# A change to a kernel

A Trainium2 kernel in raw Bass. Each change is traced through the code before it is run; then its result is given, and at the end why.

## The inputs

From the reference program:

~~~python
D_MODEL = 1024
BATCH = 1
SEQ = 1024
DEPTH = 1
DEC_BATCH = 8
DEC_SEQ = 4
PAST_LEN = 2048
PAGE_SIZE = 128
RW_HEADS = 8
RW_HEAD_DIM = 64
RW_WIDTH = RW_HEADS * RW_HEAD_DIM
DECAY_LORA = 64
A_LORA = 64
GATE_LORA = 128
RW_PROJ = 3 * RW_WIDTH + DECAY_LORA + A_LORA + GATE_LORA
RW_SPLITS = (RW_WIDTH, 2 * RW_WIDTH, 3 * RW_WIDTH, 3 * RW_WIDTH + DECAY_LORA, 3 * RW_WIDTH + DECAY_LORA + A_LORA)
LNX_EPS = 64e-5
MLA_HEADS = 8
QK_NOPE = 64
QK_ROPE = 32
V_DIM = 64
Q_LORA = 384
KV_LORA = 256
MLA_WIDTH = MLA_HEADS * V_DIM
MLA_PROJ = Q_LORA + KV_LORA + QK_ROPE
MLA_SCALE = (QK_NOPE + QK_ROPE) ** -0.5
ROPE_THETA = 10000.0
Q_BLOCK = 128
IN_PROJ = MLA_PROJ + RW_PROJ
MIX_WIDTH = RW_WIDTH + MLA_WIDTH
N_MEM = 256
MEM_HEADS = 4
MEM_HEAD_DIM = D_MODEL // MEM_HEADS
MEM_SCALE = MEM_HEAD_DIM ** -0.5
D_FF = 2816
CONV_W = 3
NORM_EPS = 1e-6
kernel_name = 'hymba_rwkv7_mla_memory_convffn_step'
~~~

The reference program's inputs, by name, type and shape:

~~~text
x_prompt: float32 [1, 1024, 1024]
x_sample: float32 [8, 4, 1024]
cache_mla_latent: float32 [1, 160, 128, 256]
cache_mla_krope: float32 [1, 160, 128, 32]
cache_mem_k: float32 [1, 8, 256, 4, 256]
cache_mem_v: float32 [1, 8, 256, 4, 256]
state_rwkv: float32 [1, 8, 8, 64, 64]
state_rwkv_shift: float32 [1, 8, 1792]
state_ffn_conv: float32 [1, 8, 2, 5632]
page_table: int32 [8, 16]
mem_prompt: float32 [1, 256, 1024]
g_mix: float32 [1, 1024]
w_in: float32 [1, 1024, 2464]
q_norm_g: float32 [1, 384]
kv_norm_g: float32 [1, 256]
w_uq: float32 [1, 384, 768]
w_ukv: float32 [1, 256, 1024]
g_mla_out: float32 [1, 512]
rw_mu: float32 [1, 1792]
rw_w0: float32 [1, 512]
rw_w2: float32 [1, 64, 512]
rw_a0: float32 [1, 512]
rw_a2: float32 [1, 64, 512]
rw_g2: float32 [1, 128, 512]
rw_k_k: float32 [1, 512]
rw_k_a: float32 [1, 512]
rw_r_k: float32 [1, 8, 64]
rw_lnx_g: float32 [1, 512]
rw_lnx_b: float32 [1, 512]
w_o: float32 [1, 1024, 1024]
g_mem_q: float32 [1, 1024]
g_mem_kv: float32 [1, 1024]
w_mq: float32 [1, 1024, 1024]
w_mk: float32 [1, 1024, 1024]
w_mv: float32 [1, 1024, 1024]
w_mo: float32 [1, 1024, 1024]
g_ffn: float32 [1, 1024]
w_up: float32 [1, 1024, 5632]
conv_w: float32 [1, 3, 5632]
conv_b: float32 [1, 5632]
w_down: float32 [1, 2816, 1024]
g_final: float32 [1024]
~~~

## The kernel

This version passes the check below. Parts that the changes do not touch are left out, as marked.

~~~python
from contextlib import ExitStack
import numpy as np
import concourse.bass as bass
from concourse import mybir
F32 = mybir.dt.float32
FR = mybir.dt.float32r
I32 = mybir.dt.int32
ALU = mybir.AluOpType
ACT = mybir.ActivationFunctionType
AX = mybir.AxisListType.X
P = 128
D = 1024
TP, NB, TSEQ = 1024, 8, 4
# ... lines 14 to 17 left out
NH, HD = 8, 64
NOPE, ROPE = 64, 32
QL, KVL = 384, 256
QK, KK = QL // P, KVL // P
# ... lines 22 to 24 left out
CH = 64
NCH = TP // CH
TR = TP + CH
PAST, PAGE = 2048, 128
NPG = PAST // PAGE
NM, MH, MD = 256, 4, 256
# ... lines 31 to 94 left out
class Chain:
    def __init__(self, eng, sem, base=0):
        self.eng, self.sem, self.n, self.base = eng, sem, 0, base
    def __call__(self, ins):
        ins.then_inc(self.sem, 1)
        self.n += 1
        self.eng.wait_ge(self.sem, self.base + self.n)
class K:
    def __init__(self, nc, ctx, io):
        self.nc, self.ctx, self.io = nc, ctx, io
        self.sems = []
        self.psum = ctx.enter_context(nc.psum_tensor("psum", [P, 8 * 512], F32))
        self.bank = [self.psum[:, i * 512:(i + 1) * 512] for i in range(8)]
    def sb(self, ctx, name, shape, dt=F32):
        return ctx.enter_context(self.nc.sbuf_tensor(name, shape, dt))
    def at(self, base, name, shape, dt=F32, words=0):
        return self.nc.alloc_sbuf_tensor_at(name, shape, dt, offset=base + 4 * words)
    def sem(self, name):
        self.sems.append(self.nc.alloc_semaphore(name=name))
        return self.sems[-1]
# ... lines 115 to 118 left out
    def debug(self, name, ap):
        d = self.io.get("dbg_" + name)
        if d is not None:
            sem = self.sem("dbg_" + name)
            with self.nc.Block() as block:
                @block.sync
                def _(sp):
                    sp.dma_start(d, ap).then_inc(sem, 16)
                    sp.wait_ge(sem, 16)
# ... lines 128 to 130 left out
    def mask(self, name, w=P, rows=P):
        return self.masks[0:rows, MK[name]:MK[name] + w]
def third(ap, n):
    return ap[:, n * C3:(n + 1) * C3]
def rms_stage(k, name, src, nk, gain, dst, eps_d, T_=T, cols=(C3, 3)):
    nc = k.nc
    cw, cn = cols
    sq_done, sum_done, rt_done, rc_done, sq_free = [k.sem(f"{name}_{s}") for s in ("sq", "sum", "rt", "rc", "sqfree")]
# ... lines 139 to 172 left out
def memory_keys_stage(k, name, w, nk, n_m, rhs, epilogue, engine="vector", cols=(C3, 3), m_of=None, after=None, ahead=2):
    nc = k.nc
    cw, cn = cols
    w_in = [k.sem(f"{name}_w{j}") for j in range(2)]
    made, taken = k.sem(f"{name}_made"), k.sem(f"{name}_taken")
    wv = w.rearrange("(k p) m -> p k m", p=P)
    m_of = m_of or (lambda m: m)
    with ExitStack() as ctx:
        slot = k.sb(ctx, f"{name}_slot", [P, 2, nk, P])
        with nc.Block() as block:
# ... lines 183 to 212 left out
            def take(eng):
                eng.sem_inc(taken, 2)
                def step(m, j):
                    for n in range(cn):
                        eng.wait_ge(made, cn * m + n + 1)
# ... lines 218 to 230 left out
class Norm:
    def __init__(self, k, name, src, gain, H, L, full, sq, acc, plain=(), src_wait=None, bank=5):
        self.bank = k.bank[bank:bank + 3]
        self.k, self.src, self.gain, self.H, self.L, self.full, self.sq, self.acc = k, src, gain, H, L, full, sq, acc
        self.plain, self.src_wait, self.n = plain, src_wait, len(src)
        self.S = {x: k.sem(f"{name}_{x}") for x in ("sq", "added", "sums", "root", "inv", "full", "high", "low",
                                                    "plain_high", "plain_low")}
    def act(self, act):
        k, S = self.k, self.S
        for t, ap in self.plain:
            act.activation(self.H[:, t, :], ap, ACT.Copy).then_inc(S["plain_high"], 1)
# ... lines 242 to 251 left out
        if self.H is not None:
            for n in range(3):
                for i in range(self.n):
                    act.wait_ge(S["full"], n * self.n + i + 1)
                    act.activation(third(self.H[:, i + len(self.plain), :], n), third(self.full[:, i + len(self.plain), :], n),
                                   ACT.Copy).then_inc(S["high"], 1)
    def pe(self, pe):
        k, S = self.k, self.S
        pe.wait_ge(S["added"], self.n - 1)
        for n in range(3):
            pe.matmul(self.bank[n][:, 0:C3], k.mask("ones"), third(self.acc, n), start=True, stop=True).then_inc(S["sums"], 1)
# ... lines 263 to 267 left out
        k, S, o = self.k, self.S, len(self.plain)
# ... lines 269 to 296 left out
    for kk in range(nk):
# ... lines 298 to 300 left out
def linear_stage(k, name, w, n_m, groups, H, L, engine="vector", norm=None, first=(), then=(), after=None, drain_wait=None):
    nc = k.nc
    w_in = [k.sem(f"{name}_w{j}") for j in range(2)]
    w_high, w_low, made, taken = [k.sem(f"{name}_{s}") for s in ("w_high", "w_low", "made", "taken")]
# ... lines 305 to 310 left out
    with ExitStack() as ctx:
        slot = k.sb(ctx, f"{name}_slot", [P, 2, DK * P])
        part = k.sb(ctx, f"{name}_part", [P, 2, 2, DK * P], FR)
        with nc.Block() as block:
            @block.sync
            def _(sp):
                for dst, src, sem in first:
                    sp.dma_start(dst, src).then_inc(sem, 16)
                for j in range(2):
                    sp.dma_start(slot[:, j], w[j]).then_inc(w_in[j], 16)
                for dst, src, sem in then:
                    sp.dma_start(dst, src).then_inc(sem, 16)
# ... lines 323 to 327 left out
            def _(pool):
                def divide(i, m, j, free=True):
# ... lines 330 to 332 left out
                    pool.tensor_tensor(part[:, j, 0], slot[:, j], k.mask("ones", 1).broadcast_to([P, D]), ALU.mult).then_inc(w_high, 1)
# ... lines 334 to 351 left out
            def drain(eng):
                eng.sem_inc(taken, 2)
                if drain_wait:
                    eng.wait_ge(*drain_wait)
                m0 = 0
                for count, ep in groups:
                    def step(m, j):
                        for n in range(3):
                            eng.wait_ge(made, 3 * (m0 + m) + n + 1)
# ... lines 361 to 383 left out
def load_stage(k):
    nc, io = k.nc, k.io
    s_load = k.sem("s_load")
# ... lines 387 to 392 left out
def proj_stage(k, H, L, x):
# ... lines 394 to 398 left out
    s_x = [k.sem(f"x0_{i}") for i in range(4)]
    s_rot, s_zero, s_kr = [k.sem(f"kr_{x}") for x in ("rot", "zero", "own")]
# ... lines 401 to 420 left out
TILES = TP // P
# ... lines 422 to 424 left out
def mla_prompt_stage(k, cq_low, qabs, qrope):
    nc, io = k.nc, k.io
    S = {n: k.sem(f"mp_{n}") for n in (
# ... lines 428 to 430 left out
    w_in = [k.sem(f"mp_w{j}") for j in range(2)]
    cq, lat = k.cqkv[:, 0:QK, :], k.cqkv[:, QK:QK + KK, :]
    B, QH, UKV = k.bank, NOPE + ROPE, 2 * HD
    with ExitStack() as ctx:
# ... lines 435 to 444 left out
        pT = k.sb(ctx, "mp_pT", [P, 2, T])
        ot = k.sb(ctx, "mp_ot", [P, TILES, 2 * HD])
        stat = k.sb(ctx, "mp_stat", [P, 4, TILES])
# ... lines 448 to 450 left out
        with nc.Block() as block:
            @block.sync
            def _(sp):
# ... lines 454 to 460 left out
                sp.wait_ge(nkv.S["full"], 3 * KK)
# ... lines 462 to 485 left out
            def _(pe):
                nkv.pe(pe)
                nq.pe(pe)
                def piece(h, j, p):
# ... lines 490 to 498 left out
                    elif p < 5:
                        n = p - 3
                        if n == 0:
                            pe.wait_ge(S["q_taken"], 3 * h + 3)
                            pe.wait_ge(S["qr_taken"], 3 * h + 3)
                            pe.wait_ge(nkv.S["full"], 3 * KK)
# ... lines 505 to 517 left out
                    elif p == 6:
                        pe.wait_ge(S["v_taken"], h + 1)
                        for kk in range(KK):
                            mm = pe.transpose(B[7][:, kk * P:(kk + 1) * P], ukv[:, j, kk, :], k.mask("ident"))
                        mm.then_inc(S["ukt_made"], 1)
                    else:
                        pe.wait_ge(S["ukt_taken"], h + 1)
                        for kk in range(KK):
# ... lines 526 to 528 left out
                def scores(h, j, i):
# ... lines 530 to 534 left out
                    mm = pe.matmul(B[2 * (i % 2) + i // 4][:, i % 4 * P:(i % 4 + 1) * P], k.mask("ident"), k.mask("causal"),
                                   start=False, stop=True, skip_group_check=True)
                    mm.then_inc(S["s_made"], 1)
                def transposes(h, i):
                    pe.wait_ge(S["e_done"], TILES * h + i + 1)
                    for g in range(GROUPS[i]):
                        n = GSUM[i] - GROUPS[i] + g
                        pe.wait_ge(S["t_taken"], NG * h + n + 1)
                        for t in range(4 * g, min(4 * g + 4, i + 1)):
                            mm = pe.transpose(B[4 + n % 2][:, (t % 4) * P:(t % 4 + 1) * P], pr[:, i % 2, t * P:(t + 1) * P],
                                              k.mask("ident"))
                        mm.then_inc(S["t_made"], 1)
                def values(h, j, i):
                    pe.wait_ge(S["t_taken"], NG * h + GSUM[i] + 2)
                    pe.wait_ge(S["o_taken"], TILES * h + i + 1)
                    for t in range(i + 1):
                        mm = pe.matmul(B[6][:, 0:HD], pT[:, i % 2, t * P:(t + 1) * P], v[:, j, t * HD:(t + 1) * HD],
                                       start=(t == 0), stop=(t == i))
                    mm.then_inc(S["o_made"], 1)
                def outputs(h, g):
                    pe.wait_ge(S["o_taken"], TILES * h + 4 * g + 5)
                    for t in range(4):
                        mm = pe.transpose(B[7][:, t * P:(t + 1) * P], ot[:, 4 * g + t, :], k.mask("ident"))
                    mm.then_inc(S["ot_made"], 1)
                def head(it, j, follows=True):
                    h = 2 * it + j
                    for i in range(TILES):
# ... lines 562 to 566 left out
                        if follows:
                            if i == 0:
                                pe.wait_ge(S["qabs_taken"], h + 1)
                                if j == 0:
                                    pe.wait_ge(S["ot_taken"], 2 * it + 1)
                            if i == 6 and j == 1:
                                pe.wait_ge(S["ot_taken"], 2 * it + 2)
                            piece(h + 1, 1 - j, i)
                        values(h, j, i)
                        if j == 1 and i == 5:
                            pe.wait_ge(S["v_taken"] if follows else S["qabs_taken"], h + 2 if follows else NH)
                            outputs(h, 0)
                        if j == 1 and i == 7:
                            pe.wait_ge(S["qabs_taken"], h + 2 if follows else NH)
                            if not follows:
                                pe.wait_ge(S["ot_taken"], 2 * it + 2)
# ... lines 583 to 589 left out
                with pe.Fori(0, NH // 2 - 1) as it:
                    head(it, 0)
                    head(it, 1)
                head(NH // 2 - 1, 0)
                head(NH // 2 - 1, 1, False)
            @block.scalar
            def _(act):
# ... lines 597 to 599 left out
                def exponential(h, i):
                    act.wait_ge(S["m_ready"], TILES * h + i + 1)
                    act.activation(pr[:, i % 2, 0:(i + 1) * P], k.psum[:, 1024 * (i % 2):1024 * (i % 2) + (i + 1) * P],
                                   ACT.Exp, bias=negm[:, i:i + 1], scale=SCALE,
                                   accum_out=rsum[:, i:i + 1]).then_inc(S["e_done"], 1)
                def copy_out(h, i):
                    for g in range(GROUPS[i]):
# ... lines 607 to 609 left out
                        act.activation(pT[:, i % 2, 512 * g:512 * g + w], B[4 + n % 2][:, 0:w], ACT.Copy)\
                           .then_inc(S["t_taken"], 1)
                def piece(h, j, p):
                    if p < 3:
                        act.wait_ge(S["q_made"], 3 * h + p + 1)
                        act.activation(third(qT[0:NOPE, j, :], p), B[7][0:NOPE, 0:C3], ACT.Copy).then_inc(S["q_taken"], 1)
                    elif p < 5:
                        n = p - 3
                        act.wait_ge(S["k_made"], 2 * h + n + 1)
                        act.activation(kT[0:NOPE, j, n * 512:(n + 1) * 512], B[7][0:NOPE, :], ACT.Copy)\
                           .then_inc(S["k_taken"], 1)
                    elif p == 5:
                        act.wait_ge(S["v_made"], h + 1)
                        act.activation(v[:, j, :], B[7], ACT.Copy).then_inc(S["v_taken"], 1)
                    elif p == 6:
                        act.wait_ge(S["ukt_made"], h + 1)
                        act.activation(ukT[:, j, :], B[7][0:HD, 0:KVL], ACT.Copy).then_inc(S["ukt_taken"], 1)
# ... lines 627 to 639 left out
                with act.Fori(0, NH // 2 - 1) as it:
                    head(it, 0)
                    head(it, 1)
                head(NH // 2 - 1, 0)
                head(NH // 2 - 1, 1, False)
            @block.vector
            def _(dve):
                nkv.dve(dve)
                nq.dve(dve)
                dve.sem_inc(S["o_taken"], 1)
                dve.sem_inc(S["ot_taken"], 1)
                for j in range(2):
                    dve.tensor_copy(kT[NOPE:QH, j, :], k.krope[64:96, 0:TP]).then_inc(S["kr_there"], 1)
                def maximum(h, i):
                    ps = k.psum[:, 1024 * (i % 2):1024 * (i % 2) + (i + 1) * P]
                    dve.wait_ge(S["s_made"], TILES * h + i + 1)
                    dve.reduce_max(mx[:, i:i + 1], ps, AX).then_inc(S["maxed"], 1)
                    dve.wait_ge(S["maxed"], TILES * h + i + 1)
                    dve.tensor_scalar(negm[:, i:i + 1], mx[:, i:i + 1], -SCALE, None, ALU.mult).then_inc(S["m_ready"], 1)
                def piece(h, j, p):
                    if p < 3:
                        n, c = 3 * h + p + 1, slice(p * C3, (p + 1) * C3)
# ... lines 662 to 671 left out
                    elif p == 7:
                        dve.wait_ge(S["qabs_made"], h + 1)
                        for kk in range(KK):
# ... lines 675 to 680 left out
                def head(it, j, follows=True):
                    h = 2 * it + j
                    for i in range(TILES):
                        dve.wait_ge(S["e_done"], TILES * h + i + 1)
                        dve.reciprocal(rinv[:, i:i + 1], rsum[:, i:i + 1]).then_inc(S["r_done"], 1)
# ... lines 686 to 691 left out
                        dve.wait_ge(S["o_made"], TILES * h + i + 1)
                        dve.wait_ge(S["r_done"], TILES * h + i + 1)
                        dve.tensor_scalar(ot[:, i, j * HD:(j + 1) * HD], B[6][:, 0:HD], rinv[:, i:i + 1], None, ALU.mult)\
                           .then_inc(S["o_taken"], 1)
                        if j == 1 and i in (5, 7):
                            g = (i - 5) // 2
                            dve.wait_ge(S["ot_made"], 2 * it + g + 1)
                            dve.tensor_copy(k.mla[:, bass.ds(it, 1), g * 512:(g + 1) * 512], B[7].unsqueeze(1))\
                               .then_inc(S["ot_taken"], 1)
                for p in range(8):
                    piece(0, 0, p)
                maximum(0, 0)
                maximum(0, 1)
                with dve.Fori(0, NH // 2 - 1) as it:
                    head(it, 0)
                    head(it, 1)
                head(NH // 2 - 1, 0)
                head(NH // 2 - 1, 1, False)
def mla_sample_stage(k, free_y, free_cq, qabs, qrope):
    nc, io = k.nc, k.io
    R = NH * TSEQ
    GP, LW, GC = 4, KVL + ROPE, 4 * PAGE
# ... lines 714 to 721 stand in the diff
    kT = k.at(free_cq, "ms_kT", [P, 2, KK, GC])
    krT = k.at(free_cq, "ms_krT", [ROPE, 2, GC], words=2 * KK * GC)
    with ExitStack() as ctx:
        pages = k.sb(ctx, "ms_pages", [1, NB * NPG], I32)
        keys = k.sb(ctx, "ms_keys", [P, 2, NPG, LW])
        kr0 = k.sb(ctx, "ms_kr0", [ROPE, TS])
        qb = k.sb(ctx, "ms_qb", [P, 2, KK, R])
        qrb = k.sb(ctx, "ms_qrb", [ROPE, 2, R])
        krn = k.sb(ctx, "ms_krn", [ROPE, 2, TSEQ])
        newT = k.sb(ctx, "ms_newT", [P, 2, KK, TSEQ])
# ... lines 732 to 742 stand in the diff
                step(2 * i + 1, 1, True)
# ... lines 744 to 759 stand in the diff
                for j in range(2):
                    eng.wait_ge(S["o_made"], 2 * i + j - 1)
                    load(2 * i + j, j)
        with nc.Block() as block:
# ... lines 764 to 780 stand in the diff
                        for kk in range(KK):
                            pe.transpose(B[2 * (g % 2) + kk][:, c], keys[:, j, pg, kk * P:(kk + 1) * P], k.mask("ident"))
                        mm = pe.transpose(B[4][0:ROPE, c], keys[:, j, pg, KVL:LW], k.mask("ident"))
                    mm.then_inc(S["t_made"], 1)
                def scores(b, j, g):
                    pe.wait_ge(S["q_there"], 4 * (b + 1))
                    pe.wait_ge(S["t_taken"], 3 * (NGP * b + g + 2))
                    pe.wait_ge(S["s_taken"], NGP * b + g + 1)
                    for kk in range(KK):
                        pe.matmul(B[5][0:R, :], qb[:, j, kk, :], kT[:, g % 2, kk, :], start=(kk == 0), stop=False)
                    pe.matmul(B[5][0:R, :], qrb[:, j, :], krT[:, g % 2, :], start=False, stop=True).then_inc(S["s_made"], 1)
                def new_tokens(b, j):
                    pe.wait_ge(S["ot_taken"], b + 1)
                    for kk in range(KK):
                        pe.matmul(new_sc, qb[:, j, kk, :], newT[:, j, kk, :], start=(kk == 0), stop=False)
                    pe.matmul(new_sc, qrb[:, j, :], krn[:, j, :], start=False, stop=True)
                    for kk in range(KK):
# ... lines 798 to 804 stand in the diff
                    mm.then_inc(S["pt_made"], 1)
                    pe.transpose(x_tr, sc[:, j, PAST:], k.mask("ident", R, R)).then_inc(S["x_made"], 1)
# ... lines 807 to 818 stand in the diff
                        scores(b - 1, 1 - j, NGP - 1)
                        new_tokens(b - 1, 1 - j)
                    transposes(b, j, 1)
                    scores(b, j, 0)
                    if before:
                        probabilities(b - 1, 1 - j)
                    transposes(b, j, 2)
# ... lines 826 to 831 stand in the diff
                    scores(b, j, NGP - 1)
# ... lines 833 to 838 stand in the diff
                pe.wait_ge(S["w"], 16 * KK)
                for h in range(NH):
                    for kk in range(KK):
                        mm = pe.matmul(B[h % 2][h % 2 * HD:(h % 2 + 1) * HD, h // 2 * TS:(h // 2 + 1) * TS],
                                       wuv[:, kk, h, :], olT[:, kk, h, :, :].rearrange("p b t -> p (b t)"),
                                       start=(kk == 0), stop=(kk == KK - 1))
                mm.then_inc(S["uv_made"], 1)
            @block.scalar
            def _(act):
                act.activation(kr0[:, :], k.krope[64:96, TP:T], ACT.Copy).then_inc(S["kr0"], 1)
                act.sem_inc(S["t_taken"], 3)
                act.sem_inc(S["ot_taken"], 1)
                act.wait_ge(S["kr0"], 1)
                def copy_keys(b, j, g):
                    act.wait_ge(S["t_made"], NGP * b + g + 1)
                    act.activation(krT[:, g % 2, :], B[4][0:ROPE, :], ACT.Copy).then_inc(S["t_taken"], 1)
                    for kk in range(KK):
                        act.activation(kT[:, g % 2, kk, :], B[2 * (g % 2) + kk], ACT.Copy).then_inc(S["t_taken"], 1)
                def exponential(b, j):
                    act.wait_ge(S["m_ready"], b + 1)
                    act.activation(sc[:, j, :], sc[:, j, :], ACT.Exp, bias=stat[:, 1:2], scale=SCALE, accum_out=stat[:, 2:3])\
                       .then_inc(S["e_done"], 1)
                def copy_probabilities(b):
# ... lines 862 to 871 stand in the diff
                                   ACT.Copy).then_inc(S["q_there"], 1)
                    act.activation(qrb[:, j, :], qrope[:, bass.ds(b, 1), :, :].rearrange("p b h t -> p (b h t)"),
                                   ACT.Copy).then_inc(S["q_there"], 1)
                    act.activation(krn[:, j, :], kr0[:, bass.ds(b * TSEQ, TSEQ)], ACT.Copy).then_inc(S["q_there"], 1)
                    act.activation(newT[:, j, :, :], lat[:, :, bass.ds(TP + b * TSEQ, TSEQ)], ACT.Copy)\
                       .then_inc(S["q_there"], 1)
                    copy_keys(b, j, 0)
                    copy_keys(b, j, 1)
                    if before:
                        exponential(b - 1, 1 - j)
                        copy_probabilities(b - 1)
                    copy_keys(b, j, 2)
                    if before:
                        copy_outputs(b - 1)
                    copy_keys(b, j, 3)
                def tail(b, j):
                    exponential(b, j)
                    copy_probabilities(b)
                    copy_outputs(b)
                batches(act, step, tail)
            @block.vector
            def _(dve):
                dve.sem_inc(S["s_taken"], 1)
                def scores(b, j, g):
                    dve.wait_ge(S["s_made"], NGP * b + g + 1)
                    dve.tensor_copy(sc[:, j, g * GC:(g + 1) * GC], B[5][0:R, :]).then_inc(S["s_copied"], 1)
                    dve.reduce_max(gmax[:, g:g + 1], B[5][0:R, :], AX).then_inc(S["s_taken"], 1)
                def maximum(b, j):
                    dve.wait_ge(S["n_made"], b + 1)
                    dve.tensor_tensor(sc[:, j, PAST:], new_sc, k.mask("new_causal", TSEQ, R), ALU.add).then_inc(S["n_masked"], 1)
                    dve.wait_ge(S["n_masked"], 2 * b + 1)
                    dve.reduce_max(gmax[:, NGP:], sc[:, j, PAST:], AX).then_inc(S["n_masked"], 1)
                    dve.wait_ge(S["n_masked"], 2 * b + 2)
                    dve.wait_ge(S["s_taken"], NGP * (b + 1) + 1)
                    dve.reduce_max(stat[:, 0:1], gmax[:, :], AX).then_inc(S["maxed"], 1)
                    dve.wait_ge(S["maxed"], b + 1)
                    dve.tensor_scalar(stat[:, 1:2], stat[:, 0:1], -SCALE, None, ALU.mult).then_inc(S["m_ready"], 1)
                    dve.tensor_copy(new[:, :], new_tr).then_inc(S["new_taken"], 1)
# ... lines 910 to 921 stand in the diff
                        maximum(b - 1, 1 - j)
                        divide(b - 1, 1 - j)
# ... lines 924 to 929 stand in the diff
                    scores(b, j, NGP - 1)
# ... lines 931 to 936 stand in the diff
                    dve.tensor_copy(k.mla[j * HD:(j + 1) * HD, :, TP:T],
                                    B[j][j * HD:(j + 1) * HD, 0:4 * TS].rearrange("p (h n) -> p h n", h=4))
def rwkv_prep_stage(k, c, a, kk, keep):
    nc, io, rw = k.nc, k.io, k.rw
    B = k.bank
    S = {n: k.sem(f"rp_{n}") for n in (
        "in", "w", "own", "zero", "last", "shifted", "half", "tanh", "z_made", "z_taken", "a_made", "a_taken", "kk", "sq", "ss_made",
        "root", "inv", "bc_made", "bc_taken", "out")}
    G = 4
    with ExitStack() as ctx:
        sh0 = k.sb(ctx, "rp_sh0", [P, RWK, NB])
        last = k.sb(ctx, "rp_last", [P, RWK, 1 + NB])
        tmp = k.sb(ctx, "rp_tmp", [P, 2, T])
        w2 = k.sb(ctx, "rp_w2", [P, 512])
        hb = k.sb(ctx, "rp_hb", [P, 2 * G])
        with nc.Block() as block:
            @block.sync
            def _(sp):
                sp.dma_start(sh0[:, :, :], io["shift0"]).then_inc(S["in"], 16)
                sp.dma_start(keep[:, :], io["keep"]).then_inc(S["in"], 16)
                sp.dma_start(w2[0:64, :], io["rw_w2"]).then_inc(S["w"], 16)
                sp.dma_start(w2[64:128, :], io["rw_a2"]).then_inc(S["w"], 16)
# ... lines 959 to 968 left out
            def _(pe):
# ... lines 970 to 983 left out
                for q in range(G):
                    pe.wait_ge(S["sq"], q + 1)
                    for n in range(3):
                        mm = pe.matmul(B[4 + n][32 * q:32 * q + 32, 0:C3], k.mask("pick", 32), third(tmp[:, q % 2, :], n),
# ... lines 988 to 1021 left out
            def _(dve):
# ... lines 1023 to 1025 left out
                dve.tensor_copy(last[:, :, 1:], rw[:, :, TP + TSEQ - 1:T:TSEQ]).then_inc(S["last"], 1)
                dve.wait_ge(S["last"], 2)
                order = [12] + [m for m in range(RWK) if m != 12]
                for n, m in enumerate(order):
# ... lines 1030 to 1032 left out
                    own(dve.tensor_tensor(t[:, TP:T:TSEQ], sh0[:, m, :], p[:, TP:T:TSEQ], ALU.subtract))
# ... lines 1034 to 1066 left out
def rwkv_chunk_stage(k, c, b, kk, keep):
    nc, io, rw = k.nc, k.io, k.rw
    B = k.bank
    S = {n: k.sem(f"rc_{n}") for n in (
        "masks", "zero", "prev", "exp", "bd", "a_made", "vt_made", "a_taken", "l_taken", "vt_taken",
        "kkt_taken", "lev_made", "n_taken", "t_taken", "mv_made", "mv_taken", "wt_made", "wt_taken", "sa_made", "sa_taken",
        "o_made", "o_taken", "st_made", "s1", "s_ready", "out",
        "ut_made", "ut_taken", "sb_zero", "sx_made", "sx_taken", "ex", "ns_made", "sum", "ns_done")}
    sb_in = [k.sem(f"rc_sb_in{j}") for j in range(2)]
    s_out = [k.sem(f"rc_s_out{j}") for j in range(2)]
    ps = k.psum[:, :].rearrange("p (b n) -> p b n", b=8)
    NT_, N_, TT_ = 0, 1, 2
    with ExitStack() as ctx:
# ... lines 1080 to 1092 left out
        def pe_common(pe, c_):
            pe.wait_ge(S["bd"], 10 * (c_ + 1))
            for hf in range(2):
                pe.wait_ge(S["s_ready"], 4 * (c_ + 1))
                pe.wait_ge(S["o_taken"], 4 * (c_ + 1))
# ... lines 1098 to 1103 left out
                for p in (2 * hf, 2 * hf + 1):
                    for j in range(3):
                        mm = pe.transpose(B[p][:, (1 + j) * P:(2 + j) * P], BK[:, p, j, :], k.mask("ident"))
                mm.then_inc(S["vt_made"], 1)
            for lev in range(LEVELS):
                for hf in range(2):
# ... lines 1110 to 1119 left out
                    for p in (2 * hf, 2 * hf + 1):
                        o = B[4 + p]
                        if lev == 0:
                            pe.matmul(o[:, 0:P], W[:, p, N_, :], A4[:, p, 0, :], start=True, stop=True)
                            pe.matmul(o[:, P:256], A4[:, p, 0, :], W[:, p, N_, :], start=True, stop=True)
                            mm = pe.transpose(o[:, 384:512], KR[:, p, 0, :], k.mask("ident"))
# ... lines 1126 to 1144 left out
        def act_common(act, c_):
# ... lines 1146 to 1156 left out
            for lev in range(LEVELS - 1):
                for hf in range(2):
# ... lines 1159 to 1164 left out
                    else:
                        act.activation(W[:, pp, N_, :], ps[:, bk, P:256], ACT.Copy).then_inc(S["n_taken"], 1)
                    if lev == 0:
                        act.activation(tm[:, pp, 3, :], ps[:, bk, 384:512], ACT.Copy).then_inc(S["kkt_taken"], 1)
                        act.wait_ge(S["mv_made"], i)
                        act.activation(MV[:, pp, :], ps[:, pp, 0:P], ACT.Copy).then_inc(S["mv_taken"], 1)
            for hf in range(2):
                pp = slice(2 * hf, 2 * hf + 2)
                act.wait_ge(S["wt_made"], 2 * c_ + hf + 1)
                act.activation(WT[:, pp, :], ps[:, pp, P:2 * P], ACT.Copy).then_inc(S["wt_taken"], 1)
        def dve_common(dve, c_, g):
            tok, before = bass.ds(c_ * CH, CH), bass.ds(c_ * CH, CH)
            dve.wait_ge(S["s_ready"], 4 * (c_ + 1))
            dve.wait_ge(S["o_taken"], 4 * (c_ + 1))
# ... lines 1179 to 1211 left out
        with nc.Block() as block:
# ... lines 1213 to 1226 left out
            def _(pe):
                pe.wait_ge(S["zero"], 3)
                with pe.Fori(0, NCH) as c_:
# ... lines 1230 to 1238 left out
                    for hf in range(2):
# ... lines 1240 to 1247 left out
                        mm.then_inc(S["o_made"], 1)
            @block.scalar
            def _(act):
                with act.Fori(0, NCH) as c_:
                    act_common(act, c_)
                    act.wait_ge(S["exp"], 3 * (c_ + 1))
                    for p in range(4):
                        act.activation(S1[:, p, :], St[:, p, :], ACT.Copy, scale=ex[:, 0, p, CH - 1:CH]).then_inc(S["s1"], 1)
            @block.vector
            def _(dve):
# ... lines 1258 to 1260 left out
                dve.sem_inc(S["o_taken"], 4)
                with dve.Fori(0, NCH) as c_:
# ... lines 1263 to 1268 left out
                    for hf in range(2):
                        dve.wait_ge(S["o_made"], 2 * c_ + hf + 1)
# ... lines 1271 to 1273 left out
                        for hh in range(2):
                            h, pp = slice(hh * HD, (hh + 1) * HD), slice(2 * hf, 2 * hf + 2)
                            dve.tensor_copy(c[h, pp, bass.ds(1 + c_ * CH, CH)], ps[h, pp, 384 + hh * CH:384 + (hh + 1) * CH])\
                               .then_inc(S["o_taken"], 1)
# ... lines 1278 to 1281 left out
        with nc.Block() as block:
# ... lines 1283 to 1305 left out
            def _(pe):
                pe_common(pe, G)
                for p in range(4):
# ... lines 1309 to 1323 left out
                    pe.transpose(B[p][:, P:2 * P], S1[:, p, :], k.mask("ident")).then_inc(S["sx_made"], 1)
# ... lines 1325 to 1333 left out
                    mm.then_inc(S["o_made"], 1)
                    pe.wait_ge(S["ex"], 2 * (p + 1))
                    if p >= 2:
                        pe.wait_ge(S["sum"], p - 1)
# ... lines 1338 to 1344 left out
            def _(act):
                act_common(act, G)
                for p in range(4):
                    act.wait_ge(S["sx_made"], p + 1)
                    act.activation(SA[:, p, :], B[p][:, P:2 * P], ACT.Copy).then_inc(S["sx_taken"], 1)
            @block.vector
            def _(dve):
                dve.wait_ge(S["masks"], 32)
                dve_common(dve, G, 1)
                for p in range(4):
# ... lines 1355 to 1362 left out
                    dve.wait_ge(S["o_made"], 2 * NCH + p + 1)
# ... lines 1364 to 1368 left out
                    new = ps[:, 4 + 2 * (p % 2):6 + 2 * (p % 2), :].rearrange("p a n -> p (a n)").rearrange("p (b v) -> p b v", b=NB)
                    dve.tensor_tensor(sb, sb, new, ALU.add).then_inc(S["sum"], 1)
                    dve.wait_ge(S["sum"], p + 1)
                    end = ex[:, 0, p, TSEQ - 1:TS:TSEQ]
                    dve.tensor_tensor(sb, sb, end.unsqueeze(2).broadcast_to([P, NB, P]), ALU.mult).then_inc(S["ns_done"], 1)
def rwkv_out_stage(k, y):
    nc, io, rw = k.nc, k.io, k.rw
    B = k.bank
    S = {n: k.sem(f"ro_{n}") for n in ("w", "sig", "gated", "mean", "c_done", "sq", "var", "root", "inv", "rk", "made",
# ... lines 1378 to 1380 left out
    with ExitStack() as ctx:
# ... lines 1382 to 1386 left out
        with nc.Block() as block:
# ... lines 1388 to 1391 left out
            def _(pe):
                for q in range(G):
                    for n in range(3):
# ... lines 1395 to 1397 left out
                        pe.matmul(B[i % 4][:, 0:C3], k.mask("headones"), Y(q, n), start=True, stop=True).then_inc(S["mean"], 1)
# ... lines 1399 to 1471 left out
def memory_kv_stage(k, kmT, vm):
    nc, io = k.nc, k.io
    S = {n: k.sem(f"mk_{n}") for n in ("in", "w", "v_made", "v_taken", "out")}
    with ExitStack() as ctx:
# ... lines 1476 to 1487 left out
        with nc.Block() as block:
# ... lines 1489 to 1498 left out
            def _(act):
                for mt in range(2):
                    for n in range(2):
                        act.wait_ge(S["v_made"], 2 * mt + n + 1)
                        act.activation(vm[:, mt, n * 512:(n + 1) * 512], k.bank[2 * mt + n], ACT.Copy).then_inc(S["v_taken"], 1)
# ... lines 1504 to 1509 left out
def memory_attention_stage(k, q, kmT, vm, H, L):
    nc, io = k.nc, k.io
    B = k.bank
    names = ("q_there", "s_made", "maxed", "m_ready", "e_done", "r_done", "p_scaled", "t_made", "t_taken", "o_made", "o_high", "o_taken")
    S = {n: k.sem(f"ma_{n}") for n in names}
    def put(dve, cols, ps, S, i):
        dve.tensor_copy(H[:, :, cols], ps).then_inc(S["o_high"], 1)
        dve.wait_ge(S["o_high"], i + 1)
        dve.tensor_tensor(L[:, :, cols], ps, H[:, :, cols].bitcast(F32), ALU.subtract).then_inc(S["o_taken"], 1)
    with ExitStack() as ctx:
        qt = k.sb(ctx, "ma_q", [P, DK, P])
        pr = k.sb(ctx, "ma_p", [P, MH, NM])
        pT = k.sb(ctx, "ma_pT", [P, MH, 2, P])
        st = k.sb(ctx, "ma_st", [P, 4, MH])
        with nc.Block() as block:
            @block.tensor
            def _(pe):
                with pe.Fori(0, TILES) as i:
# ... lines 1528 to 1533 left out
                    pe.wait_ge(S["p_scaled"], i + 1)
# ... lines 1535 to 1540 left out
                    pe.wait_ge(S["o_taken"], i + 1)
# ... lines 1542 to 1547 left out
                    mm.then_inc(S["o_made"], 1)
            @block.scalar
            def _(act):
                with act.Fori(0, TILES) as i:
                    act.activation(qt[:, :, :], q[:, :, bass.ds(i * P, P)], ACT.Copy).then_inc(S["q_there"], 1)
                    act.wait_ge(S["m_ready"], i + 1)
                    for h in range(MH):
                        act.activation(pr[:, h, :], B[h // 2][:, h % 2 * NM:(h % 2 + 1) * NM], ACT.Exp, bias=st[:, 1, h:h + 1],
                                       scale=MSCALE, accum_out=st[:, 2, h:h + 1]).then_inc(S["e_done"], 1)
# ... lines 1557 to 1560 left out
            def _(dve):
                dve.sem_inc(S["o_taken"], 1)
                with dve.Fori(0, TILES) as i:
                    dve.wait_ge(S["s_made"], i + 1)
                    dve.reduce_max(st[:, 0, :], k.psum[:, 0:1024].rearrange("p (h n) -> p h n", h=MH), AX).then_inc(S["maxed"], 1)
                    dve.wait_ge(S["maxed"], i + 1)
                    dve.tensor_scalar(st[:, 1, :], st[:, 0, :], -MSCALE, None, ALU.mult).then_inc(S["m_ready"], 1)
                    dve.wait_ge(S["e_done"], MH * (i + 1))
                    dve.reciprocal(st[:, 3, :], st[:, 2, :]).then_inc(S["r_done"], 1)
                    dve.wait_ge(S["r_done"], i + 1)
                    dve.tensor_tensor(pr[:, :, :], pr[:, :, :], st[:, 3, :].unsqueeze(2).broadcast_to([P, MH, NM]), ALU.mult)\
                       .then_inc(S["p_scaled"], 1)
                    dve.wait_ge(S["o_made"], i + 1)
                    put(dve, bass.ds(i * P, P), k.psum[:, 2048:3072].rearrange("p (c n) -> p c n", c=DK), S, i)
    Z = {n: k.sem(f"mz_{n}") for n in names}
    kv_in = [k.sem(f"mz_kv{j}") for j in range(2)]
    with ExitStack() as ctx:
# ... lines 1578 to 1580 left out
        pT = k.sb(ctx, "mz_pT", [P, 2, P])
        st = k.sb(ctx, "mz_st", [P, 4])
        with nc.Block() as block:
            @block.sync
            def _(sp):
# ... lines 1586 to 1591 left out
                with sp.Fori(1, NB // 2) as it:
                    for j in range(2):
                        sp.wait_ge(Z["o_made"], 2 * it + j - 1)
                        load(2 * it + j, j)
            @block.tensor
            def _(pe):
                with pe.Fori(0, NB // 2) as it:
                    for j in range(2):
# ... lines 1600 to 1606 left out
                        pe.wait_ge(Z["p_scaled"], b + 1)
# ... lines 1608 to 1631 left out
                    dve.tensor_scalar(st[:, 1:2], st[:, 0:1], -MSCALE, None, ALU.mult).then_inc(Z["m_ready"], 1)
# ... lines 1633 to 1635 left out
                    dve.tensor_scalar(pr[:, :], pr[:, :], st[:, 3:4], None, ALU.mult).then_inc(Z["p_scaled"], 1)
# ... lines 1637 to 1640 left out
    B = k.bank
# ... lines 1642 to 1645 left out
    S = {n: k.sem(f"ff_{n}") for n in (
        "past_in", "zero", "w_high", "w_low", "up_made", "up_taken", "past", "u_free", "c_first", "c_mid", "c_done", "cap", "tanh",
        "g_done", "hid_full", "hid_high", "hid_low", "down_made", "down_taken", "out")}
# ... lines 1649 to 1927 left out
def build(nc, arrays):
# ... lines 1929 to 1933 left out
    for name, shape in DEBUG.items():
        io["dbg_" + name] = nc.dram_tensor("dbg_" + name, shape, F32, kind="ExternalOutput").ap()
# ... lines 1936 to 1984 left out
~~~

## The check

Each version is built for the chip and then run in the instruction-level simulator with its race detector on. The run must end, and the outputs must be finite and agree with the reference within bounds. A version can fail by a data race, a semaphore race, a deadlock, NaN or inf, wrong values, a read of memory that it has not written, or a refusal by the build. The simulator fills memory that was never written with NaN and refuses most reads of bytes that still belong to an earlier tile. The race detector takes semaphore waits and drains, with what follows from them, as order. Queue order serves between TensorE's matmuls and transposes, except in the row-tile case below; on another engine it does not order a compute instruction's write after an earlier compute instruction's read, whatever the distance. It also counts as data races, when nothing orders them, two engines on one PSUM bank and 32-partition quadrant, reads included; two matmuls from different row tiles of one tiling mode into one bank and quadrant; and two Pool instructions in which different Q7 cores both read or both write the same 16 partitions, the cores being counted from each operand's start partition. A wait on an engine's compute instruction covers its earlier compute instructions. Most reads of SBUF or PSUM bytes last written under another tensor's name are refused, padding included.

## Change 1, to the kernel above

~~~diff
--- before.py
+++ after.py
@@ -714,8 +714,10 @@
     NGP = NPG // GP
     S = {n: k.sem(f"ms_{n}") for n in (
         "pg", "w", "kr0", "q_there", "t_made", "t_taken", "s_made", "s_copied", "s_taken", "n_made", "n_masked", "new_taken",
-        "maxed", "m_ready", "e_done", "r_done", "pt_made", "pt_taken", "x_made", "x_taken", "p_scaled", "o_made", "ot_taken", "uv_made")}
-    k_in = [[k.sem(f"ms_k{j}{g}") for g in range(NGP)] for j in range(2)]
+        "maxed", "m_ready", "e_done", "r_done", "pt_made", "pt_taken", "x_made", "x_taken", "o_made", "o_taken", "ot_made", "ot_taken", "uv_made")}
+    LOADED = (0, 1, 3, 4, 6), (2, 5, 7)
+    k_in = [[[k.sem(f"ms_k{e}{j}{g}") for g in range(NGP)] for j in range(2)] for e in "sp"]
+    loads = [[2 * sum(n % 8 in mine for n in range(GP * g, GP * (g + 1))) for g in range(NGP)] for mine in LOADED]
     B = k.bank
     lat = k.cqkv[:, QK:QK + KK, :]
     sc = k.at(free_y, "ms_sc", [R, 2, PAST + TSEQ])
@@ -732,11 +734,13 @@
         new = k.sb(ctx, "ms_new", [TSEQ, KVL])
         pT = k.sb(ctx, "ms_pT", [P, NPG * R])
         pnT = k.sb(ctx, "ms_pnT", [TSEQ, R])
+        ol = k.sb(ctx, "ms_ol", [R, KVL])
         olT = k.sb(ctx, "ms_olT", [P, KK, NH, NB, TSEQ])
         gmax = k.sb(ctx, "ms_gmax", [R, NGP + 1])
         stat = k.sb(ctx, "ms_stat", [R, 4])
         wuv = k.sb(ctx, "ms_wuv", [P, KK, NH, HD])
-        new_sc, new_tr, x_tr, o_ps = B[7][0:R, 0:TSEQ], B[7][0:TSEQ, 16:16 + KVL], B[7][0:TSEQ, 288:288 + R], B[7][:, 384:384 + KK * R]
+        new_sc, new_tr, x_tr = B[7][0:R, 0:TSEQ], B[7][0:TSEQ, 16:16 + KVL], B[7][0:TSEQ, 288:288 + R]
+        o_ps, o_tr = B[7][0:R, 0:KVL], B[7][:, 384:384 + KK * R]
         def batches(eng, step, tail):
             step(0, 0, False)
             with eng.Fori(0, (NB - 2) // 2) as i:
@@ -744,16 +748,16 @@
                 step(2 * i + 2, 0, True)
             step(NB - 1, 1, True)
             tail(NB - 1, 1)
-        def load_keys(eng, groups):
+        def load_keys(eng, e):
             eng.wait_ge(S["pg"], 16)
             def load(b, j):
-                for g in groups:
-                    for n in range(GP * g, GP * (g + 1)):
+                for n in range(NPG):
+                    if n % 8 in LOADED[e]:
                         page = eng.value_load(pages[0:1, bass.ds(b * NPG + n, 1)], min_val=0, max_val=io["lat"].shape[0] - 1)
                         eng.dma_start(keys[:, j, n, 0:KVL], io["lat"][bass.ds(page, 1)].rearrange("a p c -> p (a c)"))\
-                           .then_inc(k_in[j][g], 16)
+                           .then_inc(k_in[e][j][n // GP], 16)
                         eng.dma_start(keys[:, j, n, KVL:LW], io["kr"][bass.ds(page, 1)].rearrange("a p c -> p (a c)"))\
-                           .then_inc(k_in[j][g], 16)
+                           .then_inc(k_in[e][j][n // GP], 16)
             load(0, 0)
             load(1, 1)
             with eng.Fori(1, NB // 2) as i:
@@ -764,17 +768,18 @@
             @block.sync
             def _(sp):
                 sp.dma_start(pages[:, :], io["pages"]).then_inc(S["pg"], 16)
-                load_keys(sp, (0, 2))
+                load_keys(sp, 0)
                 for kk in range(KK):
                     sp.dma_start(wuv[:, kk, :, :], io["w_ukv"].rearrange("h p (k m) -> p k h m", k=KK)[:, kk, :, HD:])\
                       .then_inc(S["w"], 16)
             @block.gpsimd
             def _(pool):
-                load_keys(pool, (1, 3))
+                load_keys(pool, 1)
             @block.tensor
             def _(pe):
                 def transposes(b, j, g):
-                    pe.wait_ge(k_in[j][g], 32 * GP * (b // 2 + 1) if isinstance(b, int) else 16 * GP * (b - j + 2))
+                    for e in range(2):
+                        pe.wait_ge(k_in[e][j][g], 8 * loads[e][g] * (b - j + 2))
                     pe.wait_ge(S["t_taken"], 3 * (NGP * b + g + 1))
                     for n in range(GP):
                         pg, c = GP * g + n, slice(n * PAGE, (n + 1) * PAGE)
@@ -798,7 +803,8 @@
                         mm = pe.transpose(new_tr[:, kk * P:(kk + 1) * P], newT[:, j, kk, :], k.mask("ident"))
                     mm.then_inc(S["n_made"], 1)
                 def probabilities(b, j):
-                    pe.wait_ge(S["p_scaled"], b + 1)
+                    pe.wait_ge(S["e_done"], b + 1)
+                    pe.wait_ge(S["new_taken"], b + 1)
                     pe.transpose(B[6][:, 0:P], k.mask("ident"), k.mask("ident"))
                     for n in range(NPG):
                         mm = pe.transpose(B[6][:, n * R:(n + 1) * R], sc[:, j, n * PAGE:(n + 1) * PAGE], k.mask("ident", R, R))
@@ -807,12 +813,15 @@
                 def outputs(b, j):
                     pe.wait_ge(S["pt_taken"], b + 1)
                     pe.wait_ge(S["x_taken"], b + 1)
+                    for n in range(NPG):
+                        pe.matmul(o_ps, pT[:, n * R:(n + 1) * R], keys[:, j, n, 0:KVL], start=(n == 0), stop=False)
+                    pe.matmul(o_ps, pnT[:, :], new[:, :], start=False, stop=True).then_inc(S["o_made"], 1)
+                def turn_outputs(b):
+                    pe.wait_ge(S["o_taken"], b + 1)
                     for kk in range(KK):
-                        o, c = o_ps[:, kk * R:(kk + 1) * R], slice(kk * P, (kk + 1) * P)
-                        for n in range(NPG):
-                            pe.matmul(o, keys[:, j, n, c], pT[:, n * R:(n + 1) * R], start=(n == 0), stop=False)
-                        mm = pe.matmul(o, new[:, c], pnT[:, :], start=False, stop=True)
-                    mm.then_inc(S["o_made"], 1)
+                        mm = pe.matmul(o_tr[:, kk * R:(kk + 1) * R], ol[:, kk * P:(kk + 1) * P], k.mask("ident", R, R),
+                                       start=True, stop=True)
+                    mm.then_inc(S["ot_made"], 1)
                 def step(b, j, before):
                     transposes(b, j, 0)
                     if before:
@@ -826,6 +835,8 @@
                     if before:
                         outputs(b - 1, 1 - j)
                     scores(b, j, 1)
+                    if before:
+                        turn_outputs(b - 1)
                     transposes(b, j, 3)
                     scores(b, j, 2)
                 def tail(b, j):
@@ -833,6 +844,7 @@
                     new_tokens(b, j)
                     probabilities(b, j)
                     outputs(b, j)
+                    turn_outputs(b)
                 pe.wait_ge(S["kr0"], 1)
                 batches(pe, step, tail)
                 pe.wait_ge(S["ot_taken"], NB + 1)
@@ -862,10 +874,10 @@
                     act.wait_ge(S["pt_made"], b + 1)
                     act.activation(pT[:, :], B[6], ACT.Copy).then_inc(S["pt_taken"], 1)
                 def copy_outputs(b):
-                    act.wait_ge(S["o_made"], b + 1)
+                    act.wait_ge(S["ot_made"], b + 1)
                     for kk in range(KK):
                         last = act.activation(olT[:, kk, :, bass.ds(b, 1), :],
-                                              o_ps[:, kk * R:(kk + 1) * R].rearrange("p (h t) -> p h t", h=NH), ACT.Copy)
+                                              o_tr[:, kk * R:(kk + 1) * R].rearrange("p (h t) -> p h t", h=NH), ACT.Copy)
                     last.then_inc(S["ot_taken"], 1)
                 def step(b, j, before):
                     act.activation(qb[:, j, :, :], qabs[:, :, bass.ds(b, 1), :, :].rearrange("p k b h t -> p k (b h t)"),
@@ -910,12 +922,14 @@
                 def divide(b, j):
                     dve.wait_ge(S["e_done"], b + 1)
                     dve.reciprocal(stat[:, 3:4], stat[:, 2:3]).then_inc(S["r_done"], 1)
-                    dve.wait_ge(S["r_done"], b + 1)
-                    dve.tensor_scalar(sc[:, j, :], sc[:, j, :], stat[:, 3:4], None, ALU.mult).then_inc(S["p_scaled"], 1)
                 def new_probabilities(b):
                     dve.wait_ge(S["x_made"], b + 1)
                     dve.wait_ge(S["new_taken"], b + 1)
                     dve.tensor_copy(pnT[:, :], x_tr).then_inc(S["x_taken"], 1)
+                def take_outputs(b):
+                    dve.wait_ge(S["o_made"], b + 1)
+                    dve.wait_ge(S["r_done"], b + 1)
+                    dve.tensor_scalar(ol[:, :], o_ps, stat[:, 3:4], None, ALU.mult).then_inc(S["o_taken"], 1)
                 def step(b, j, before):
                     if before:
                         scores(b - 1, 1 - j, NGP - 1)
@@ -924,6 +938,7 @@
                     scores(b, j, 0)
                     if before:
                         new_probabilities(b - 1)
+                        take_outputs(b - 1)
                     scores(b, j, 1)
                     scores(b, j, 2)
                 def tail(b, j):
@@ -931,6 +946,7 @@
                     maximum(b, j)
                     divide(b, j)
                     new_probabilities(b)
+                    take_outputs(b)
                 batches(dve, step, tail)
                 dve.wait_ge(S["uv_made"], 1)
                 for j in range(2):
~~~

### Trace

1. The diff, hunk by hunk.
 - Names: `p_scaled` goes; `o_taken` and `ot_made` come. `k_in` becomes `[e][j][g]`, 16 semaphores, with a `loads` table.
 - New SBUF tile `ol` [32, 256]. `o_ps` becomes B[7][0:32, 0:256]; `o_tr` is B[7][:, 384:448].
 - `load_keys`: pages are shared between SP and Pool by `n % 8`.
 - `transposes`: waits on two semaphores, count `8 * loads[e][g] * (b - j + 2)`.
 - `probabilities`: waits `e_done` and `new_taken`.
 - `outputs`: operands swapped, 17 matmuls into `o_ps`. `turn_outputs`: two matmuls into `o_tr`.
 - ACT `copy_outputs`: waits `ot_made`, reads `o_tr`.
 - DVE: scaling of `sc` removed; `take_outputs` added. The step and tail functions call the new pieces.

2. Page counts. LOADED[0] holds 0,1,3,4,6 and LOADED[1] holds 2,5,7, which together cover 0..7 once. Group 0 (pages 0–3) has 3 for SP and 1 for Pool; group 1 (4–7) has 2 and 2; groups 2 and 3 repeat them. So `loads` is [6,4,6,4] and [2,4,2,4], in DMAs. Each DMA adds 16. At b=0, j=0 the wait is 16*loads, one batch. At b=2 it is 32*loads; at b=7, j=1 it is 8*loads*8 = 64*loads, four batches on slot 1. All exact, for an integer or a loop expression.

3. Could a later batch's DMA fill an earlier count? `load(2*i+j, j)` is issued after `o_made >= 2*i+j-1`. For batch 2 that is 1, meaning outputs(0) finished. PE passed all of batch 0's `k_in` waits before it, and both readers of `keys[:, 0]` (transposes and outputs) are earlier on PE. `o_made` still rises once per batch. No mixing and no overwrite of live keys.

4. Shapes of `outputs`. lhsT `pT[:, n*R:(n+1)*R]` is [128,32] and rhs `keys[:, j, n, 0:KVL]` is [128,256], giving [32,256], 1 KiB of bank 7. The last has lhsT `pnT` [4,32] and rhs `new` [4,256], the same shape. `start` stands only at n=0 and nothing else enters the bank during the group, so the accumulation holds. `turn_outputs`: lhsT `ol[:, kk*P:...]` is [32,128], rhs ident [32,32], giving [128,32] = ol transposed. The second `start=True` clears bits, not data, as the Trainium skill's PSUM page states, so the kk=0 columns survive.

5. Row tiles: every operand here starts at partition 0 (K = 128, 32 or 4), so two different row tiles of one mode do not meet in bank 7.

6. `o_ps` now overlaps `new_sc` (columns 0:4) and `new_tr` (16:272). Is either still being read? `new_sc` is read by DVE ahead of `n_masked`, which precedes `m_ready`, then `e_done`. `new_tr` is read by `tensor_copy(new...)` with `new_taken`. PE waits both in `probabilities(b-1)`, before its x transpose and before `outputs(b-1)`. The x_tr read closes with `x_taken`. Bank 7 is quiet on DVE when outputs begins.

7. Is ACT in bank 7 then? Its last access is `copy_outputs(b-2)`, and `new_tokens(b-1)` waited `ot_taken >= b`, with one seed increment: copies 0..b-2 are complete. Clean.

8. After outputs: DVE waits `o_made`, reads `o_ps`, increments `o_taken`; PE's `turn_outputs` waits for it before writing `o_tr`; ACT waits `ot_made`. PE next enters bank 7 in `new_tokens(b)`, behind `ot_taken >= b+1`, and DVE's next read is behind `n_made`. In between PE uses banks 2, 3, 4 and 5, then 0, 1 and 4. Each handover in bank 7 has its wait, including the whole-quadrant rule.

9. Waits lost with `p_scaled`. It covered the DVE scaling of `sc`, which is gone. `sc[:, j]` is now last written by ACT Exp, in place, with `e_done`; PE waits for it. DVE's max over `sc[:, j, PAST:]` and its earlier copies precede `m_ready`, on which Exp waits. Reuse of the slot: DVE's scores(b, j, 0) waits `s_made` of a PE matmul later than `probabilities(b-2)`. Closed.

10. `stat[:, 3:4]` is read by `take_outputs(b)` and rewritten by reciprocal(b+1) on the same engine, where queue order does not count. Reciprocal(b+1) waits `e_done >= b+2`; that Exp waited `m_ready >= b+2`, produced by a DVE instruction after `take_outputs(b)`. Covered through ACT. The read itself waits `r_done >= b+1`. The Exp's `accum_out` to `stat[:, 2:3]` is likewise after reciprocal(b) through `m_ready`.

11. `ol`: DVE write b+1 waits `o_made` b+2, whose matmul follows `turn_outputs(b)` on PE. First written before first read by `o_taken`. `new`: its rewrite in maximum(b) waits `n_made`, after outputs(b-1). `pnT` waits `x_made`, also after outputs(b-1). `pT`: rewritten after `pt_made`, likewise later.

12. Deadlock, middle trip b. PE: transposes 2 needs keys group 1 copied, which ACT does before Exp. outputs(b-1) needs `pt_taken` (ACT before copy_keys 2) and `x_taken` (DVE after scores(b,0)). scores(b,1) needs `t_taken >= 3*(4b+3)`, seed plus groups through 1, and `s_taken >= 4b+2`, seed plus scores(b,0). DVE has issued that before `take_outputs`. turn_outputs needs `o_taken`: DVE needs only `o_made` and `r_done`. ACT's copy_keys(b,2) needs PE transposes 2, already issued; then it waits `ot_made`, given by PE before transposes 3. No cycle.

13. First trip and tail. Step 0 has no "before" parts on any engine. Tail b=7: new_tokens waits `ot_taken >= 8`, met by copy_outputs(6). probabilities, outputs and turn_outputs match DVE's divide, new_probabilities, take_outputs and ACT's copy_outputs. The final `ot_taken >= 9` is met.

14. Values: Exp rows are (h,t) by key, the row sum includes the four new tokens, and dividing [32,256] rows by that sum equals the earlier scaling. `o_tr` has the old `o_ps` layout, so `olT` is unchanged.

15. Legality and space: DVE reads one PSUM operand with a per-partition SBUF scalar and writes SBUF fp32. `ol` adds 1 KiB per partition; the total cannot be formed. Nine more semaphores; their release is in left-out lines. SP's body now has 10 `value_load` calls per load instead of 8; register handling by the builder is not shown.

16. Weighing: no fault was found. The riskiest new access is the `o_ps` write over `new_sc` and `new_tr` in the shared bank 7, closed by `pe.wait_ge(S["new_taken"], b + 1)` and the `x_taken` wait. The forecast is a pass, with slight doubt left for build resources out of sight.

Verdict before the run: it passes the check (chance of passing: 91 in 100).

### Result

The version passed the check.

## Why change 1 passed

A near version failed with a data race:

~~~text
PsumBankConflict: PSUM bank conflict (core 0): PE WRITE(psum) and the earlier DVE READ(psum) both use PSUM bank 7, partitions 0-31, and nothing orders them: the earlier instruction is DVE instruction #476 and engine PE is only synchronized with DVE instructions through #475.
Prior Instruction I-5061 : DVE TensorCopy out=[dt.float32@ms_new_set:[[256, 4], [1, 256]]] in=[dt.float32@psum_set+3600:[[4096, 4], [1, 256]]]  update:S[ms_new_taken]++1
[cut]
~~~

From that version to this one:

~~~diff
--- before.py
+++ after.py
@@ -805,4 +805,5 @@
                 def probabilities(b, j):
                     pe.wait_ge(S["e_done"], b + 1)
+                    pe.wait_ge(S["new_taken"], b + 1)
                     pe.transpose(B[6][:, 0:P], k.mask("ident"), k.mask("ident"))
                     for n in range(NPG):
~~~

Removing `p_scaled` could most easily have broken bank 7. In `maximum`, DVE issues the `m_ready` instruction first and then `dve.tensor_copy(new[:, :], new_tr).then_inc(S["new_taken"], 1)`. `e_done` follows from `m_ready`, so PE waiting on `e_done` alone is ordered after DVE only up to that `tensor_scalar`, not after the copy behind it. The old `p_scaled` came from a later DVE instruction, so it also covered the copy.

This version adds `pe.wait_ge(S["new_taken"], b + 1)` before `x_tr` is written. The near version differs by that line alone. Its message names the `ms_new` copy, read at `psum_set+3600` (7 * 512 + 16, the start of `new_tr`), as DVE instruction #476, with PE synchronized only through #475. The PE write is cut off. It is likely the transpose into `x_tr`, on the same bank and partitions 0-3, because `outputs` already waits for `x_taken`, which DVE raises after the copy.

The deciding rule is that two engines on one bank and 32-partition quadrant need an order even at different columns. The check states it, and the Trainium skill's PSUM page says the chip raises an error there, reads included.

The trace in hindsight. Step 6 decided it: it places the `new_taken` wait "before its x transpose and before `outputs(b-1)`", which is the order the near version lacks. Step 9 lists for `p_scaled` only the scaling of `sc`; that wait also covered the copy into `new`, which step 6 handles separately. Step 16 ranks the `o_ps` write as riskiest, though the `x_tr` transpose is the earlier bank 7 write and `outputs` has `x_taken` besides. Step 15 left open the space total, the release of nine more semaphores and the registers for 10 `value_load` calls, all resting on left-out lines or the builder. The pass settles these for the build and simulator.

To carry over. When a change removes an instruction whose semaphore another engine waited on, list every earlier instruction on its engine that the wait also covered, above all reads of a shared PSUM bank, and find the wait that now orders each before the next write there.
